# A change to a kernel

A Trainium2 kernel in Tile. Each change is traced through the code before it is run; then its result is given, and at the end why.

## The inputs

From the reference program:

~~~python
D_MODEL = 1024
BATCH = 1
SEQ = 256
DEPTH = 2
GRID_W = 64
MEM_LEN = 256
HEAD_DIM = 64
Q_BLOCK = 128
ROPE_THETA = 10000.0
LN_EPS = 1e-5
RMS_EPS = 1e-6
NA_HEADS = 4
NA_ROWS = 8
NA_COLS = 16
GQA_HEADS = 8
GQA_KV_HEADS = 2
GQA_GROUP = GQA_HEADS // GQA_KV_HEADS
MLA_HEADS = 4
MLA_Q_RANK = 256
MLA_KV_RANK = 128
MLA_NOPE = 64
MLA_ROPE = 32
MLA_V = 64
N_BRANCH = 3
A_WIDTH = NA_HEADS * HEAD_DIM
B_WIDTH = GQA_HEADS * HEAD_DIM
C_WIDTH = MLA_HEADS * MLA_V
IN_SPLITS = (A_WIDTH, A_WIDTH, A_WIDTH,
             B_WIDTH, GQA_KV_HEADS * HEAD_DIM, GQA_KV_HEADS * HEAD_DIM,
             MLA_Q_RANK, MLA_KV_RANK, MLA_ROPE,
             N_BRANCH * D_MODEL)
IN_COLS = sum(IN_SPLITS)
MEM_HEADS = 4
MEM_HEAD_DIM = D_MODEL // MEM_HEADS
D_FF = ((8 * D_MODEL // 3 + 127) // 128) * 128
N_EXPERTS = 8
TOP_K = 2
N_DENSE = (DEPTH + 1) // 2
N_MOE = DEPTH // 2
ALPHA = (2 * DEPTH) ** 0.25
BETA = (8 * DEPTH) ** -0.25
ATT_HEADS = D_MODEL // HEAD_DIM
MAX_REACH = 2048
def setup_inputs(seed=0):
    out = dict(first_inputs(seed))
    for name, value in second_inputs(seed + 1).items():
        if name != "x":
            out[name + "_2"] = value
    return out
def setup_inputs(seed=0):
    import zlib
    import numpy as np
    out = dict(_drawn_inputs(seed))
    spreads = {}
    factors = {'na_rpb': 2.83,
     'gqa_q_norm': 8.0,
     'gqa_k_norm': 8.0,
     'mla_q_norm': 4.377,
     'mla_kv_norm': 3.814,
     'ssm_a_re_2': 200.0,
     'ssm_glu_b_2': 8.0,
     'ssm_a_im_2': 30.76,
     'ssm_log_dt_2': 34.648,
     'ssm_b_re_2': 42.792,
     'ssm_b_im_2': 42.856,
     'ssm_c_re_2': 43.44,
     'ssm_c_im_2': 42.568}
    for name, (base, spread) in spreads.items():
        noise = np.random.default_rng([zlib.crc32(name.encode()), seed]).standard_normal(out[name].shape)
        drawn = base * np.exp(spread * noise) if base else spread * noise
        out[name] = jnp.asarray(drawn.astype(out[name].dtype))
    for name, factor in factors.items():
        out[name] = (out[name] * factor).astype(out[name].dtype)
    return out
~~~

## The kernel

This version passes the check below. Parts that the changes do not touch are left out, as marked.

~~~python
import math
from contextlib import ExitStack, contextmanager
import numpy as np
import concourse.bass as bass
import concourse.tile as tile
from concourse import mybir
from concourse.bass import ds, ts
F32 = mybir.dt.float32
F32R = mybir.dt.float32r
I32 = mybir.dt.int32
AF = mybir.ActivationFunctionType
ALU = mybir.AluOpType
AX = mybir.AxisListType
PSUM = bass.MemoryType.PSUM
P = 128
T = 256
D = 1024
DEPTH = 2
ALPHA = (2 * DEPTH) ** 0.25
LN_EPS = 1e-5
RMS_EPS = 1e-6
D_FF = 2816
# ... lines 23 to 28 stand in the diff
C_PRE = 118
C_PSC = 134
# ... lines 31 to 34 left out
        self.at = [(x, k) for x in xs for k in range(x[0].shape[1])]
# ... lines 36 to 43 left out
class Net:
    def __init__(self, ctx, tc, I):
        self.tc, self.nc, self.I = tc, tc.nc, I
        nc = self.nc
        E = ctx.enter_context
        self.const = E(tc.tile_pool(name="const", bufs=1))
        self.raw = E(tc.tile_pool(name="raw", bufs=RAW))
        self.wh = E(tc.tile_pool(name="wh", bufs=WHL))
        self.wl = E(tc.tile_pool(name="wl", bufs=WHL))
# ... lines 53 to 60 stand in the diff
            nc.sync.dma_start(t, I[n])
            self.cst[n] = t
        self.ident = self.cst["ident"]
        self.pp = self.cst["pp"]
    @contextmanager
    def phase(self, name):
        with self.tc.tile_pool(name=name, bufs=1, reuse_waits="tile") as p:
# ... lines 68 to 75 stand in the diff
        t = self.keep.tile([P, n], F32, tag=tag, name=tag, bufs=bufs)
        src = bass.AP(tensor=row.tensor, offset=row.offset, ap=[[0, P], [1, n]])
# ... lines 78 to 100 stand in the diff
        for a in range(0, kb, step):
            b = min(kb, a + step)
            nc.scalar.copy(H[:, a:b], raw[:, a:b])
            nc.vector.tensor_tensor(L[:, a:b], raw[:, a:b], H[:, a:b].bitcast(F32), op=ALU.subtract)
        return H, L
    def split(self, src, H, L, scale=None):
        nc = self.nc
        if scale is None:
            nc.scalar.copy(H, src)
            nc.vector.tensor_tensor(L, src, H.bitcast(F32), op=ALU.subtract)
        else:
            nc.scalar.activation(H, src, AF.Copy, scale=scale)
            nc.vector.scalar_tensor_tensor(L, src, scale, H.bitcast(F32), op0=ALU.mult, op1=ALU.subtract)
    def mm3(self, ps, sH, sL, mH, mL, first, last, skip=False):
        mm = self.nc.tensor.matmul
        mm(ps, sH, mH, start=first, stop=False, skip_group_check=skip)
        mm(ps, sL, mH, start=False, stop=False, skip_group_check=skip)
        mm(ps, sH, mL, start=False, stop=last, skip_group_check=skip)
    def xT(self, kb, tag, bufs=1):
        pool = self.act
        if tag == "x":
            pool, bufs = self.keep, 2
# ... lines 123 to 145 stand in the diff
    def feat_mm(self, x, w, c0, outs, name="w", bank=False):
        n = len(outs) - 1
        kb = w.shape[0] // P
        for a in range(0, kb, 4):
            b = min(kb, a + 4)
            H, L = self.wtile(w[a * P:b * P, c0:c0 + P * len(outs)], name)
# ... lines 152 to 155 left out
    def transpose_to(self, src, x, k0, half, nblk, gcol=None, bcol=None, scale=None):
        nc = self.nc
        xH, xL = x
# ... lines 159 to 179 left out
    def layer_norm(self, r, idx, half, x):
        nc, v = self.nc, self.nc.vector
        st = self.sm.tile([P, 2, 6], F32, tag="ln_st", name="ln_st")
        mv = self.sm.tile([P, 2], F32, tag="ln_mv", name="ln_mv")
        rs = self.sm.tile([P, 1], F32, tag="ln_rs", name="ln_rs")
        nb = self.sm.tile([P, 1], F32, tag="ln_nb", name="ln_nb")
        for c in range(2):
            v.bn_stats(st[:, c], r[:, ts(c, 512)])
# ... lines 188 to 195 stand in the diff
        v = self.nc.vector
        for c in range(2):
            sl = ts(c, 512)
# ... lines 199 to 206 stand in the diff
        return [self.keep.tile([P, D], F32, tag=f"h{t}", name=f"h{t}", bufs=1) for t in range(2)]
    def embed(self):
        nc = self.nc
        self.h = self.new_h()
        x = self.xT(8, "x")
        rs = [self.rtile(), self.rtile()]
        for t in range(2):
            nc.sync.dma_start(rs[t], self.I["x"][ts(t, P), :])
            self.layer_norm(rs[t], 0, t, x)
        self.affine(rs, 0, self.h)
        return x
    def residual(self, x, w, idx, scale=1.0):
        r = [self.rtile(), self.rtile()]
        def evac(c):
            def f(t, ps):
                self.nc.vector.scalar_tensor_tensor(r[t][:, ts(c, 512)], self.h[t][:, ts(c, 512)], ALPHA, ps,
# ... lines 223 to 247 stand in the diff
            src, scale = pr, 1.0
        v.tensor_reduce(mx, src, axis=AX.X, op=ALU.max)
        v.tensor_scalar(ng, mx, -scale, None, op0=ALU.mult)
        for i in range(2):
            nc.scalar.activation(pr[:, i], src[:, i], AF.Exp, scale=scale, bias=ng[:, i:i + 1],
# ... lines 253 to 259 stand in the diff
        pT = self.act.tile([P, 2, T], F32, tag="pT", name="pT", bufs=4)
        tp = self.tps()
        for t in range(2):
            for kb in range(t + 1 if causal else 2):
                nc.tensor.transpose(tp[:, kb * T + t * P:kb * T + t * P + P], pr[:, t, ts(kb, P)], self.ident)
        if causal:
            nc.scalar.copy(pT[:, 0], tp[:, :T])
            nc.scalar.copy(pT[:, 1, P:], tp[:, T + P:])
        else:
# ... lines 269 to 275 stand in the diff
            mm(o, vs[i][0], pTs[i][:, 0], start=True, stop=False, skip_group_check=True)
            if causal:
                mm(o[:, P:], vs[i][1], pTs[i][:, 1, P:], start=False, stop=True, skip_group_check=True)
            else:
                mm(o, vs[i][1], pTs[i][:, 1], start=False, stop=True, skip_group_check=True)
        return ps[:, :T]
    def rope(self, dst, src, cos, sin, half, tmp):
        v = self.nc.vector
        n = src.shape[1]
        c = cos.unsqueeze(1).to_broadcast([P, n, half])
        s = sin.unsqueeze(1).to_broadcast([P, n, half])
        a, b = src[:, :, :half], src[:, :, half:]
        t1, t2 = tmp[:, 0], tmp[:, 1]
        v.tensor_tensor(t1, a, s, op=ALU.mult)
        v.tensor_tensor(t2, b, s, op=ALU.mult)
        v.tensor_tensor(dst[:, :, :half], a, c, op=ALU.mult)
        v.tensor_tensor(dst[:, :, half:], b, c, op=ALU.mult)
        v.tensor_tensor(dst[:, :, :half], dst[:, :, :half], t2, op=ALU.subtract)
        v.tensor_tensor(dst[:, :, half:], dst[:, :, half:], t1, op=ALU.add)
# ... lines 295 to 299 left out
    def hybrid(self, x, l):
        nc, v, act = self.nc, self.nc.vector, self.act
        I = self.I
# ... lines 303 to 312 left out
        qkT = act.tile([P, 4, T], F32, tag="naqk", name="naqk")
        self.lin_feat(x, w, 0, 512, lambda b, ps: nc.scalar.copy(qkT[:, b], ps), name="wna")
        z = [act.tile([P, 1440], F32, tag=f"z{t}", name=f"z{t}") for t in range(2)]
        def ev(c0, n):
            def f(t, ps):
                if n > 256:
                    nc.scalar.copy(z[t][:, c0:c0 + n // 2], ps[:, :n // 2])
                    nc.vector.tensor_copy(z[t][:, c0 + n // 2:c0 + n], ps[:, n // 2:])
# ... lines 321 to 339 stand in the diff
            return [f[t][:, h * 64:h * 64 + 64] for t in range(2)]
        za = [z[t][:, 0:256] for t in range(2)]
        zv = [z[t][:, 896:1024] for t in range(2)]
        na = [[(qkT[64 * i:64 * i + 64, b], qkT[64 * i:64 * i + 64, 2 + b], hv(za, 2 * b + i)) for i in range(2)]
# ... lines 344 to 346 left out
        kb = act.tile([P, T], F32, tag="kb", name="kb")
# ... lines 348 to 398 left out
        for t in range(2):
# ... lines 400 to 404 left out
            for src, dst in ((qc[t], qcT), (kc[t], kcT)):
                tp = self.tps()
                for h in range(4):
                    nc.tensor.transpose(tp[:96, ts(h, P)], src[:, h], self.ident)
                nc.scalar.copy(dst[:, :, ts(t, P)], tp[:96].rearrange("p (b q) -> p b q", q=P))
# ... lines 410 to 467 stand in the diff
        nc, act = self.nc, self.act
# ... lines 469 to 475 stand in the diff
                s = self.sm.tile([P, T], F32, tag="sil", name="sil", bufs=2)
                nc.scalar.activation(s, ps[:, :T], AF.Silu)
                nc.vector.tensor_tensor(s, s, ps[:, T:], op=ALU.mult)
                self.split(s, hid[0][:, 2 * c + j], hid[1][:, 2 * c + j])
        return self.residual(hid, self.I["ffn_w_down"][0], 3 + 3 * l)
    def route(self, x):
        nc, v, act = self.nc, self.nc.vector, self.act
        I = self.I
        rr = act.tile([P, 8, NE], F32, tag="rtr", name="rtr")
        nc.sync.dma_start(rr, I["moe_router"][0].rearrange("(k p) e -> p k e", p=P))
        H = act.tile([P, 8, NE], F32R, tag="rth", name="rth")
        L = act.tile([P, 8, NE], F32R, tag="rtl", name="rtl")
        self.split(rr, H, L)
        ps = self.mmps("lg")
# ... lines 490 to 499 left out
        mx = [small(f"rmx{i}", [P, 2]) for i in range(2)]
# ... lines 501 to 513 left out
        v.tensor_tensor(d, mx[1], mx[0], op=ALU.subtract)
# ... lines 515 to 518 left out
        self.gate = small("rgate")
        self.mask = small("rmask")
        v.tensor_tensor(self.gate, oh[0], b3(d), op=ALU.mult)
        v.tensor_tensor(eq, oh[1], b3(e), op=ALU.mult)
        v.tensor_tensor(self.gate, self.gate, eq, op=ALU.add)
        v.tensor_tensor(self.mask, oh[0], oh[1], op=ALU.add)
        ps = self.mmps("pos")
        mm = nc.tensor.matmul
        up, on = self.cst["upper"], self.cst["ones"]
# ... lines 528 to 540 left out
        I = self.I
        mm = nc.tensor.matmul
# ... lines 543 to 546 left out
        sl = self.cst["iota128"]
# ... lines 548 to 566 left out
    def expert(self, e, xg, pt, acc):
        nc, v, act = self.nc, self.nc.vector, self.act
        mm = nc.tensor.matmul
        wgu, wd = self.I["moe_w_gu"][0, e], self.I["moe_w_down"][0, e]
        tp = self.tps("pT")
# ... lines 572 to 577 left out
        nc.scalar.copy(ps_, tp[:, :256].rearrange("p (t s) -> p t s", s=P))
        gs = self.sm.tile([P, 1], F32, tag="gslot", name="gslot", bufs=2)
        v.tensor_copy(gs, tp[:, 256:257])
# ... lines 581 to 587 stand in the diff
                    for k in range(2):
                        self.mm3(ps[:, :n], xg[0][:, a + k], xg[1][:, a + k], H[:, k], L[:, k],
# ... lines 590 to 592 left out
            v.tensor_tensor(s[:, :n], s[:, :n], pg[:, :n], op=ALU.mult)
            tp = self.tps("eT")
            nb = n // P
            for k in range(nb):
# ... lines 597 to 603 stand in the diff
                H, L = self.wtile(wd[a * P:b * P, ts(c, 512)], "wd")
                for k in range(a, b):
                    self.mm3(py[c], hid[0][:, k], hid[1][:, k], H[:, k - a], L[:, k - a], k == 0, k == 21)
        for c in range(2):
            yh = act.tile([P, 512], F32R, tag="yh", name="yh")
# ... lines 609 to 619 stand in the diff
            self.cst[n] = act.tile(list(a.shape), F32, name=n)
            nc.sync.dma_start(self.cst[n], a)
        self.route(x)
        hs = [self.keep.tile([P, 2, D], F32R, tag="x" + q, name="hs" + q, bufs=2) for q in "hl"]
        self.hs = [[a[:, t] for t in range(2)] for a in hs]
        acc = self.h
# ... lines 626 to 637 stand in the diff
    def pre_norm(self, l):
        nc, v = self.nc, self.nc.vector
        x = self.xT(8, "x")
        for t in range(2):
            r = self.rtile()
            ss = self.sm.tile([P, 1], F32, tag="pn_s", name="pn_s")
            rs = self.sm.tile([P, 1], F32, tag="pn_r", name="pn_r")
# ... lines 645 to 650 left out
    def post_norm(self, x, w, l, out=None):
        nc, v = self.nc, self.nc.vector
        gg = [self.bcast(self.I["post_norm_2"][l, ts(c, 512)], 512, n) for c, n in enumerate(("lngt", "lnbt"))]
        ps = {}
# ... lines 655 to 661 stand in the diff
            rs = self.sm.tile([P, 1], F32, tag="po_r", name="po_r")
# ... lines 663 to 666 left out
            for c in range(2):
                sl = ts(c, 512)
# ... lines 669 to 695 left out
    def ssm_prepare(self):
        nc, v, act = self.nc, self.nc.vector, self.act
        I = self.I
        S = [P, 16]
        rot = self.rotp
# ... lines 701 to 745 left out
        re, im, ct, t1 = small("ss_re"), small("ss_im"), small("ss_ct"), small("ss_t1")
        v.scalar_tensor_tensor(im, sn, 2.0, cs, op0=ALU.mult, op1=ALU.mult)
        v.scalar_tensor_tensor(ct, sn, -2.0, sn, op0=ALU.mult, op1=ALU.mult)
        v.scalar_tensor_tensor(re, ct, 1.0, em, op0=ALU.add, op1=ALU.mult)
# ... lines 750 to 765 left out
        for p0 in range(0, 16, 8):
# ... lines 767 to 773 left out
            c0, c1 = self.cmat[:, 0, q8], self.cmat[:, 1, q8]
            tt(c0, cm[0], krb, ALU.mult)
            tt(t5, cm[1], kib, ALU.mult)
            tt(c0, c0, t5, ALU.subtract)
            tt(t5, cm[0], kib, ALU.mult)
            tt(c1, cm[1], krb, ALU.mult)
            v.scalar_tensor_tensor(c1, c1, -1.0, t5, op0=ALU.mult, op1=ALU.subtract)
# ... lines 781 to 787 stand in the diff
            phb, plb = (a[:, q4:q4 + 2].unsqueeze(2).to_broadcast(B) for a in (ph, pl))
# ... lines 789 to 795 left out
            for j, off in ((1, 0.0), (0, 0.25)):
# ... lines 797 to 799 left out
                tt(g, f, g, ALU.subtract)
                v.tensor_scalar(g, g, 0.4999999, -0.4999999, op0=ALU.min, op1=ALU.max)
                nc.scalar.activation(self.rot[:, j, q4:q4 + 2], g, AF.Sin, scale=2 * math.pi)
        self.nsin = rot.tile([P, 16], F32, name="nsin")
# ... lines 804 to 818 stand in the diff
                c = self.rot[:, 0, p, :HT].unsqueeze(1).to_broadcast(B)
                s = self.rot[:, 1, p, :HT].unsqueeze(1).to_broadcast(B)
                m1, m2, z = (act.tile([P, 2, T], F32, tag=n, name=n, bufs=b)
                             for n, b in (("sm1", 5), ("sm2", 2), ("smz", 2)))
                bq, q1, q2, qz = (a.rearrange("p (j t) -> p j t", t=HT) for a in
# ... lines 824 to 831 stand in the diff
                    if h:
                        ini = self.sm.tile([P, 2], F32, tag="sini", name="sini")
                        e = h * HT - 1
                        v.tensor_scalar(ini, z[:, :, e], self.rot[:, 0, p, HT:HT + 1], None, op0=ALU.mult)
# ... lines 836 to 840 left out
                    for j in range(2):
                        v.tensor_tensor_scan(z[:, j, ts(h, HT)], r, m1[:, j, ts(h, HT)], init[j],
# ... lines 843 to 858 stand in the diff
        self.nc.vector.scalar_tensor_tensor(dst, s, 1.0, ps, op0=ALU.add, op1=ALU.mult)
    def even(self, x):
        nc, v, act = self.nc, self.nc.vector, self.act
        I = self.I
        w = I["even_w_in_2"][0]
        re = self.load_tok("rope_e", pool=act)
# ... lines 865 to 913 stand in the diff
            v.tensor_tensor(t2, t2, y, op=ALU.mult)
            nc.scalar.activation(t2, t2, AF.Tanh, scale=math.sqrt(2 / math.pi))
            v.scalar_tensor_tensor(y, t2, 1.0, y, op0=ALU.add, op1=ALU.mult)
            gx = self.xT(4, "sgx")
# ... lines 918 to 920 left out
            def glu(b, ps):
                s = self.sm.tile([P, T], F32, tag="sil", name="sil", bufs=2)
                nc.scalar.activation(s, ps, AF.Tanh, scale=0.5, bias=hb[:, b:b + 1])
                v.scalar_tensor_tensor(s, s, 1.0, y[:, b], op0=ALU.add, op1=ALU.mult)
# ... lines 925 to 930 stand in the diff
        I = self.I
# ... lines 932 to 948 left out
            m = self.sm.tile([P, T], F32, tag="sil", name="pmx", bufs=2)
# ... lines 950 to 953 left out
        self.lin_feat(x, w, 0, 2048, pool, name="wou")
        gs = act.tile([P, 16, T], F32, tag="ogs", name="ogs")
        self.lin_feat(x, w, 2048, 2048, lambda b, ps: self.silu2(gs[:, b], ps), name="wog")
        yx = self.xT(16, "oy")
        for g in range(4):
            def ev(b, ps, g=g):
                b = 4 * g + b
                s = self.sm.tile([P, T], F32, tag="sil", name="sil", bufs=2)
                v.scalar_tensor_tensor(s, ps, self.pp[:, C_PSC + b:C_PSC + b + 1], gs[:, b],
                                       op0=ALU.mult, op1=ALU.mult)
                self.split(s, yx[0][:, b], yx[1][:, b], 0.5)
            self.lin_feat((mixed[0][:, 4 * g:4 * g + 4], mixed[1][:, 4 * g:4 * g + 4]), I["pool_w_2"][0, g], 0, 512,
# ... lines 966 to 981 stand in the diff
            with self.phase("even"):
                self.even(self.pre_norm(0))
        with self.phase("odd"):
# ... lines 985 to 991 left out
    I = {n: a[n] for n in (
        "w_in", "gqa_q_norm", "gqa_k_norm", "mla_w_uq", "mla_w_ukv", "w_proj_a", "w_proj_b", "w_proj_c", "w_out",
        "mem_wq", "mem_wkv", "mem_wo", "ffn_w_gu", "ffn_w_down", "moe_router", "moe_w_gu", "moe_w_down",
        "post_norm_2", "even_w_in_2", "even_w_out_2", "ssm_glu_w_2", "odd_w_in_2", "pool_w_2", "odd_w_out_2")}
# ... lines 996 to 1008 left out
    c0 = np.clip(c - 8, 0, 48)
# ... lines 1010 to 1038 left out
    mult = (dl <= 128).astype(int) + (dl % 4 == 0) + (dl % 16 == 0)
    mult = np.where(dl >= 0, mult, 0)
# ... lines 1041 to 1056 left out
    arrays, I = {}, {}
    for n, v in layout(inputs).items():
        arrays[f"in_{n}_dram"] = v
        I[n] = nc.dram_tensor(f"in_{n}_dram", v.shape, mybir.dt.from_np(v.dtype), kind="ExternalInput").ap()
# ... lines 1061 to 1065 left out
~~~

## The check

Each version is built for the chip and then run in the instruction-level simulator with its race detector on. The run must end, and the outputs must be finite and agree with the reference within bounds. A version can fail by a data race, a semaphore race, a deadlock, NaN or inf, wrong values, a read of memory that it has not written, or a refusal by the build. The simulator fills memory that was never written with NaN and refuses most reads of bytes that still belong to an earlier tile. Tile gives a tile its slot at its first write; tiles of one tag take their slots in the order in which the code first writes them, while other ready work may be reordered; a deadlock over slots is found when the kernel is built.

## Change 1, to the kernel above

~~~diff
--- before.py
+++ after.py
@@ -23,6 +23,12 @@
 NE = 8
 NEG = -1e30
 RAW, WHL = 6, 4
+def AFF(nc):
+    return nc.vector
+def SSE(nc):
+    return nc.gpsimd
+def NRM(nc):
+    return nc.gpsimd
 HT = 128
 C_LNG, C_LNB = 0, 56
 C_MQ, C_MKV = 112, 116
@@ -53,8 +59,9 @@
         self.keep = E(tc.tile_pool(name="keep", bufs=1))
         self.act = None
         self.sm = E(tc.tile_pool(name="sm", bufs=2))
-        self.pm = E(tc.tile_pool(name="pm", bufs=5, space=PSUM))
-        self.pt = E(tc.tile_pool(name="pt", bufs=3, space=PSUM))
+        self.pm = E(tc.tile_pool(name="pm", bufs=3, space=PSUM))
+        self.pt = E(tc.tile_pool(name="pt", bufs=2, space=PSUM))
+        self.ready = {}
         self.cst = {}
         for n in ("ident", "pp"):
             t = self.const.tile(list(I[n].shape), F32, name=n)
@@ -68,8 +75,8 @@
             old, self.act = self.act, p
             yield p
             self.act = old
-    def mmps(self, name="ps"):
-        return self.pm.tile([P, 512], F32, tag="ps", name=name)
+    def mmps(self, name="ps", tag="ps"):
+        return self.pm.tile([P, 512], F32, tag=tag, name=name)
     def tps(self, name="tp"):
         return self.pt.tile([P, 512], F32, tag="tp", name=name)
     def bcast(self, row, n, tag, bufs=1):
@@ -78,23 +85,32 @@
         self.nc.sync.dma_start(t, src)
         return t
     def rsqrt(self, out, var, n, eps, scale=1.0):
-        nc, v = self.nc, self.nc.vector
+        v = self.nc.vector
         ve = self.sm.tile([P, n], F32, tag="rs_v", name="rs_v", bufs=3)
         t = self.sm.tile([P, n], F32, tag="rs_t", name="rs_t", bufs=3)
         v.tensor_scalar(ve, var, scale, eps, op0=ALU.mult, op1=ALU.add)
         v.tensor_scalar(t.bitcast(I32), ve.bitcast(I32), 1, None, op0=ALU.arith_shift_right)
         v.tensor_scalar(out.bitcast(I32), t.bitcast(I32), -1, 0x5F375A86, op0=ALU.mult, op1=ALU.add)
+        v.tensor_scalar(ve, ve, -0.5, None, op0=ALU.mult)
         for _ in range(3):
-            v.tensor_tensor(t, out, out, op=ALU.mult)
-            v.tensor_tensor(t, t, ve, op=ALU.mult)
-            v.tensor_scalar(t, t, -0.5, 1.5, op0=ALU.mult, op1=ALU.add)
-            v.tensor_tensor(out, out, t, op=ALU.mult)
+            if n == 1:
+                v.scalar_tensor_tensor(t, out, out, ve, op0=ALU.mult, op1=ALU.mult)
+            else:
+                v.tensor_tensor(t, out, out, op=ALU.mult)
+                v.tensor_tensor(t, t, ve, op=ALU.mult)
+            v.scalar_tensor_tensor(out, t, 1.5, out, op0=ALU.add, op1=ALU.mult)
+    def fetch(self, src, name="w"):
+        k, n = src.shape
+        raw = self.raw.tile([P, k // P, n], F32, tag="raw", name=f"{name}_r")
+        self.nc.sync.dma_start(raw, src.rearrange("(k p) c -> p k c", p=P))
+        return raw
     def wtile(self, src, name="w"):
         nc = self.nc
         k, n = src.shape
         kb = k // P
-        raw = self.raw.tile([P, kb, n], F32, tag="raw", name=f"{name}_r")
-        nc.sync.dma_start(raw, src.rearrange("(k p) c -> p k c", p=P))
+        raw = self.ready.pop((src.tensor.name, src.offset), None)
+        if raw is None:
+            raw = self.fetch(src, name)
         H = self.wh.tile([P, kb, n], F32R, tag="wh", name=f"{name}_h")
         L = self.wl.tile([P, kb, n], F32R, tag="wl", name=f"{name}_l")
         step = max(1, 1024 // n)
@@ -123,23 +139,33 @@
         H = pool.tile([P, kb, T], F32R, tag=tag + "h", name=tag + "h", bufs=bufs)
         L = pool.tile([P, kb, T], F32R, tag=tag + "l", name=tag + "l", bufs=bufs)
         return H, L
-    def lin_tok(self, x, w, c0, n, evac, halves=(0, 1), name="w"):
+    def lin_tok(self, x, w, c0, n, evac, name="w", tag="ps", lag=False):
         xH, xL = x[0], x[1]
         kb = w.shape[0] // P
-        step = 2
-        ps = {h: self.mmps() for h in halves}
-        for a in range(0, kb, step):
-            b = min(kb, a + step)
-            H, L = self.wtile(w[a * P:b * P, c0:c0 + n], name)
-            for h in halves:
-                for k in range(a, b):
-                    self.mm3(ps[h][:, :n], xH[:, k, ts(h, P)], xL[:, k, ts(h, P)], H[:, k - a], L[:, k - a],
-                             k == 0, k == kb - 1)
-        for h in halves:
+        steps = list(range(0, kb, 2))
+        ps = [self.mmps(tag=tag) for _ in range(2)]
+        tail = steps[-WHL:] if lag else []
+        late = []
+        def go(h, a, H, L):
+            for k in range(a, min(kb, a + 2)):
+                self.mm3(ps[h][:, :n], xH[:, k, ts(h, P)], xL[:, k, ts(h, P)], H[:, k - a], L[:, k - a],
+                         k == 0, k == kb - 1)
+        for a in steps:
+            H, L = self.wtile(w[a * P:min(kb, a + 2) * P, c0:c0 + n], name)
+            go(0, a, H, L)
+            if a in tail:
+                late.append((1, a, H, L))
+            else:
+                go(1, a, H, L)
+        if lag:
+            evac(0, ps[0][:, :n])
+        for q in late:
+            go(*q)
+        for h in range(1 if lag else 0, 2):
             evac(h, ps[h][:, :n])
-    def lin_feat(self, x, w, c0, n, evac, name="w"):
+    def lin_feat(self, x, w, c0, n, evac, name="w", tag="ps"):
         for c in range(0, n, 2 * P):
-            ps = self.mmps()
+            ps = self.mmps(tag=tag)
             self.feat_mm(x, w, c0 + c, [ps[:, ts(i, T)] for i in range(2)], name, bank=True)
             for i in range(2):
                 evac(c // P + i, ps[:, ts(i, T)])
@@ -188,8 +214,8 @@
         v.bn_aggr(mv, st.rearrange("p a b -> p (a b)"))
         self.rsqrt(rs, mv[:, 1:2], 1, LN_EPS)
         v.scalar_tensor_tensor(nb, mv[:, 0:1], -1.0, rs, op0=ALU.mult, op1=ALU.mult)
-        for c in range(2):
-            nc.scalar.activation(r[:, ts(c, 512)], r[:, ts(c, 512)], AF.Identity, scale=rs, bias=nb)
+        nc.scalar.activation(r[:, :512], r[:, :512], AF.Identity, scale=rs, bias=nb)
+        v.tensor_scalar(r[:, 512:], r[:, 512:], rs, nb, op0=ALU.mult, op1=ALU.add)
         if x is not None:
             self.transpose_to(r, x, 0, half, 8, gcol=C_LNG + 8 * idx, bcol=C_LNB + 8 * idx)
     def affine(self, rs, idx, hs):
@@ -199,8 +225,8 @@
             g = self.bcast(self.I["lng"][idx, sl], 512, "lngt")
             b = self.bcast(self.I["lnb"][idx, sl], 512, "lnbt")
             for r, h in zip(rs, hs):
-                v.tensor_tensor(h[:, sl], r[:, sl], g, op=ALU.mult)
-                v.tensor_tensor(h[:, sl], h[:, sl], b, op=ALU.add)
+                AFF(self.nc).tensor_tensor(h[:, sl], r[:, sl], g, op=ALU.mult)
+                AFF(self.nc).tensor_tensor(h[:, sl], h[:, sl], b, op=ALU.add)
     def rtile(self):
         return self.keep.tile([P, D], F32, tag="rt", name="rt", bufs=2)
     def new_h(self):
@@ -223,25 +249,26 @@
                                                     op0=ALU.mult, op1=ALU.add)
             return f
         for c in range(2):
-            self.lin_tok(x, w, c * 512, 512, evac(c), name="wres")
+            self.lin_tok(x, w, c * 512, 512, evac(c), name="wres", lag=(c == 1))
         xo = self.xT(8, "x")
         for t in range(2):
             self.layer_norm(r[t], idx, t, xo)
         self.affine(r, idx, self.h)
         return xo
     def att_scores(self, q, k):
-        ps = self.mmps("sc")
+        ps = self.mmps("sc", "sc")
         n = len(q)
         for t in range(2):
             for j in range(n):
                 self.nc.tensor.matmul(ps[:, ts(t, T)], q[j][:, ts(t, P)], k[j], start=(j == 0), stop=(j == n - 1))
         return ps
-    def att_probs(self, ps, scale, bias=None):
+    def att_probs(self, ps, scale, bias=None, pr=None):
         nc, v = self.nc, self.nc.vector
-        pr = self.act.tile([P, 2, T], F32, tag="pr", name="pr", bufs=2)
-        mx = self.sm.tile([P, 2], F32, tag="mx", name="mx", bufs=3)
-        ng = self.sm.tile([P, 2], F32, tag="ng", name="ng", bufs=3)
-        sm = self.sm.tile([P, 2], F32, tag="sm", name="sm", bufs=3)
+        if pr is None:
+            pr = self.act.tile([P, 2, T], F32, tag="pr", name="pr", bufs=4)
+        mx = self.sm.tile([P, 2], F32, tag="mx", name="mx", bufs=4)
+        ng = self.sm.tile([P, 2], F32, tag="ng", name="ng", bufs=4)
+        sm = self.sm.tile([P, 2], F32, tag="sm", name="sm", bufs=4)
         src = ps.rearrange("p (i k) -> p i k", k=T)
         if bias is not None:
             v.scalar_tensor_tensor(pr, src, scale, bias, op0=ALU.mult, op1=ALU.add)
@@ -253,7 +280,7 @@
                                  accum_out=sm[:, i:i + 1])
         v.reciprocal(sm, sm)
         for i in range(2):
-            v.tensor_scalar(pr[:, i], pr[:, i], sm[:, i:i + 1], None, op0=ALU.mult)
+            NRM(nc).tensor_scalar(pr[:, i], pr[:, i], sm[:, i:i + 1], None, op0=ALU.mult)
         return pr
     def att_pT(self, pr, causal=False):
         nc = self.nc
@@ -269,7 +296,7 @@
             nc.scalar.copy(pT, tp.rearrange("p (k q) -> p k q", q=T))
         return pT
     def att_pv(self, vs, pTs, causal=False):
-        ps = self.mmps("pv")
+        ps = self.mmps("pv", "sc")
         mm = self.nc.tensor.matmul
         for i in range(2):
             o = ps[64 * i:64 * i + 64, :T]
@@ -321,19 +348,19 @@
                 else:
                     nc.scalar.copy(z[t][:, c0:c0 + n], ps)
             return f
+        self.lin_tok(x, w, 512, 512, ev(0, 512), name="wb")
         self.lin_tok(x, w, 1024, 512, ev(512, 512), name="wb")
-        self.lin_tok(x, w, 512, 512, ev(0, 512), name="wb")
         self.lin_tok(x, w, 1536, 416, ev(1024, 416), name="wc")
-        yT = self.xT(8, "y")
+        yT = self.xT(8, "x")
         def attend(pairs, y0, scale, bias=None):
             for b, hs in enumerate(pairs):
                 pTs = []
                 for i, (q, k, _) in enumerate(hs):
-                    bt = None
+                    pr = None
                     if bias is not None:
-                        bt = act.tile([P, 2, T], F32, tag="nab", name="nab", bufs=2)
-                        nc.sync.dma_start(bt, bias[2 * b + i].rearrange("(t q) k -> q t k", q=P))
-                    pTs.append(self.att_pT(self.att_probs(self.att_scores([q], [k]), scale, bt)))
+                        pr = act.tile([P, 2, T], F32, tag="pr", name="nab", bufs=4)
+                        nc.sync.dma_start(pr, bias[2 * b + i].rearrange("(t q) k -> q t k", q=P))
+                    pTs.append(self.att_pT(self.att_probs(self.att_scores([q], [k]), scale, pr, pr)))
                 o = self.att_pv([vv for _, _, vv in hs], pTs)
                 self.split(o, yT[0][:, y0 + b], yT[1][:, y0 + b])
         def hv(f, h):
@@ -410,58 +437,70 @@
         ml = [[(qcT[:, 2 * b + i], kcT[:, 2 * b + i], [vc[t][:, 2 * b + i] for t in range(2)]) for i in range(2)]
               for b in range(2)]
         attend(ml, 6, 96 ** -0.5)
-        gt = {}
-        def gates(c):
-            for br in range(3):
-                for t in range(2):
-                    gt[br, c, t] = act.tile([P, 512], F32, tag=f"gt{t}", name=f"gt{t}", bufs=3)
-                self.lin_tok(x, w, 1952 + 1024 * br + 512 * c, 512,
-                             lambda t, ps, c=c, br=br: nc.scalar.activation(gt[br, c, t], ps, AF.Tanh, scale=0.5),
-                             name="wg")
-        mg = [self.rtile(), self.rtile()]
-        mx = self.xT(8, "x")
-        for c in range(2):
-            gates(c)
-            for br, (nm, k0, kn) in enumerate((("w_proj_a", 0, 2), ("w_proj_b", 2, 4), ("w_proj_c", 6, 2))):
-                def ev_p(t, ps, br=br, c=c):
-                    g = gt[br, c, t]
-                    if br == 0:
-                        v.scalar_tensor_tensor(mg[t][:, ts(c, 512)], g, 1.0, ps, op0=ALU.add, op1=ALU.mult)
-                    else:
-                        v.scalar_tensor_tensor(g, g, 1.0, ps, op0=ALU.add, op1=ALU.mult)
-                        v.tensor_tensor(mg[t][:, ts(c, 512)], mg[t][:, ts(c, 512)], g, op=ALU.add)
-                self.lin_tok((yT[0][:, k0:k0 + kn], yT[1][:, k0:k0 + kn]), I[nm][l], 512 * c, 512, ev_p, name="wp")
+        gt, mg, mx = {}, [], []
+        def gates(br, c):
             for t in range(2):
-                self.transpose_to(mg[t][:, ts(c, 512)], mx, 4 * c, t, 4, scale=0.5)
+                gt[br, c, t] = act.tile([P, 512], F32, tag=f"gt{t}", name=f"gt{t}", bufs=3)
+            self.lin_tok(x, w, 1952 + 1024 * br + 512 * c, 512,
+                         lambda t, ps: nc.scalar.activation(gt[br, c, t], ps, AF.Tanh, scale=0.5), name="wg")
+        def project(br, nm, k0, kn, c):
+            def ev_p(t, ps):
+                g, m = gt[br, c, t], mg[t][:, ts(c, 512)]
+                if br == 0:
+                    v.scalar_tensor_tensor(m, g, 1.0, ps, op0=ALU.add, op1=ALU.mult)
+                else:
+                    v.scalar_tensor_tensor(g, g, 1.0, ps, op0=ALU.add, op1=ALU.mult)
+                    v.tensor_tensor(m, m, g, op=ALU.add)
+            self.lin_tok((yT[0][:, k0:k0 + kn], yT[1][:, k0:k0 + kn]), I[nm][l], 512 * c, 512, ev_p, name="wp", tag="sc")
+        for br, (nm, k0, kn) in enumerate((("w_proj_a", 0, 2), ("w_proj_b", 2, 4), ("w_proj_c", 6, 2))):
+            gates(br, 0)
+            gates(br, 1)
+            if not mg:
+                mg.extend((self.rtile(), self.rtile()))
+            if br == 2:
+                mx = self.xT(8, "x")
+            for c in range(2):
+                project(br, nm, k0, kn, c)
+                if br == 2:
+                    for t in range(2):
+                        self.transpose_to(mg[t][:, ts(c, 512)], mx, 4 * c, t, 4, scale=0.5)
         return self.residual(mx, I["w_out"][l], 1 + 3 * l)
-    def memory_kv(self, l):
-        nc, act = self.nc, self.act
-        memx = self.xT(8, "mem")
-        for t in range(2):
-            m = self.rtile()
-            nc.sync.dma_start(m, self.I["mem"][ts(t, P), :])
-            self.transpose_to(m, memx, 0, t, 8)
-        w = self.I["mem_wkv"][l]
-        self.kmT = act.tile([P, 8, T], F32, tag="kmT", name="kmT")
-        self.vm = act.tile([P, 2, D], F32, tag="vm", name="vm")
-        self.lin_feat(memx, w, 0, D, lambda b, ps: nc.scalar.copy(self.kmT[:, b], ps), name="wmk")
-        for c in range(2):
-            self.lin_tok(memx, w, D + 512 * c, 512,
-                         lambda t, ps, c=c: nc.scalar.copy(self.vm[:, t, ts(c, 512)], ps), name="wmv")
-    def memory_attention(self, x, l):
+    def mem_x(self, tag):
+        x = self.xT(8, tag)
+        m = self.act.tile([P, 2, D], F32, tag="mraw", name="mraw")
+        self.nc.sync.dma_start(m, self.I["mem"].rearrange("(t p) c -> p t c", p=P))
+        for t in range(2):
+            self.transpose_to(m[:, t], x, 0, t, 8)
+        return x
+    def memory_k(self, l, memx, part):
+        if part == 0:
+            self.kmT = self.kvp.tile([P, 8, T], F32, tag="kmT", name="kmT")
+        k = self.kmT
+        self.lin_feat(memx, self.I["mem_wkv"][l], 256 * part, 256,
+                      lambda b, ps: self.nc.scalar.copy(k[:, 2 * part + b], ps), name="wmk")
+    def memory_v(self, l, memx, c):
+        if c == 0:
+            self.vm = self.kvp.tile([P, 2, D], F32, tag="vm", name="vm")
+        vm = self.vm
+        self.lin_tok(memx, self.I["mem_wkv"][l], D + 512 * c, 512,
+                     lambda t, ps: self.nc.scalar.copy(vm[:, t, ts(c, 512)], ps), name="wmv")
+    def memory_attention(self, x, l, memx):
         nc, act = self.nc, self.act
         I = self.I
+        self.memory_v(l, memx, 0)
         qT = act.tile([P, 8, T], F32, tag="qmT", name="qmT")
         self.lin_feat(x, I["mem_wq"][l], 0, D, lambda b, ps: nc.scalar.copy(qT[:, b], ps), name="wmq")
-        yT = self.xT(8, "y")
+        yT = self.xT(8, "x")
+        pTs = [self.att_pT(self.att_probs(self.att_scores([qT[:, 2 * h + j] for j in range(2)],
+                                                          [self.kmT[:, 2 * h + j] for j in range(2)]), 1.0 / 16))
+               for h in range(4)]
+        self.memory_v(l, memx, 1)
         for h in range(4):
-            pT = self.att_pT(self.att_probs(self.att_scores([qT[:, 2 * h + j] for j in range(2)],
-                                                            [self.kmT[:, 2 * h + j] for j in range(2)]), 1.0 / 16))
-            ps = self.mmps("pv")
+            ps = self.mmps("pv", "sc")
             for j in range(2):
                 for kb in range(2):
                     nc.tensor.matmul(ps[:, ts(j, T)], self.vm[:, kb, h * 256 + j * P:h * 256 + j * P + P],
-                                     pT[:, kb], start=(kb == 0), stop=(kb == 1))
+                                     pTs[h][:, kb], start=(kb == 0), stop=(kb == 1))
             self.split(ps.rearrange("p (j q) -> p j q", q=T), yT[0][:, 2 * h:2 * h + 2], yT[1][:, 2 * h:2 * h + 2])
         return self.residual(yT, I["mem_wo"][l], 2 + 3 * l)
     def ffn(self, x, l):
@@ -469,7 +508,7 @@
         w = self.I["ffn_w_gu"][0]
         hid = self.xT(22, "hid")
         for c in range(11):
-            pss = [self.mmps("gu"), self.mmps("gu")]
+            pss = [self.mmps("gu"), self.mmps("gu", "sc")]
             for i in range(2):
                 self.feat_mm(x, w, D_FF * i + 256 * c, [ps[:, ts(i, T)] for ps in pss], "wgu")
             for j, ps in enumerate(pss):
@@ -581,7 +620,7 @@
         hid = [act.tile([P, 22, P], F32R, tag=f"eh{q}", name=f"eh{q}") for q in "hl"]
         for c in range(6):
             n = min(512, D_FF - 512 * c)
-            pa, pg = self.mmps("ea"), self.mmps("eg")
+            pa, pg = self.mmps("ea"), self.mmps("eg", "sc")
             for ps, c0 in ((pa, 512 * c), (pg, D_FF + 512 * c)):
                 for a in range(0, 8, 2):
                     H, L = self.wtile(wgu[a * P:(a + 2) * P, c0:c0 + n], "we")
@@ -597,7 +636,7 @@
                 nc.tensor.transpose(tp[:, ts(k, P)], s[:, ts(k, P)], self.ident)
             self.split(tp[:, :n].rearrange("p (k t) -> p k t", t=P), hid[0][:, 4 * c:4 * c + nb],
                        hid[1][:, 4 * c:4 * c + nb])
-        py = [self.mmps("ey"), self.mmps("ey")]
+        py = [self.mmps("ey"), self.mmps("ey", "sc")]
         for a in range(0, 22, 2):
             b = min(22, a + 2)
             for c in range(2):
@@ -609,11 +648,11 @@
             yl = act.tile([P, 512], F32R, tag="yl", name="yl")
             self.split(py[c], yh, yl, gs)
             for t in range(2):
-                o = self.mmps("eo")
+                o = self.mmps("eo", "sc")
                 mm(o, ps_[:, t], yh, start=True, stop=False)
                 mm(o, ps_[:, t], yl, start=False, stop=True)
                 v.tensor_tensor(acc[t][:, ts(c, 512)], acc[t][:, ts(c, 512)], o, op=ALU.add)
-    def moe(self, x, l, between=None):
+    def moe(self, x, l, between):
         nc, v, act = self.nc, self.nc.vector, self.act
         for n in ("iota8", "iota128", "upper", "ones"):
             a = self.I[n]
@@ -626,12 +665,19 @@
         for t in range(2):
             self.split(self.h[t], self.hs[0][t], self.hs[1][t])
             v.tensor_scalar(self.h[t], self.h[t], ALPHA, None, op0=ALU.mult)
-        self.experts(acc, 0)
-        if between is not None:
-            between()
+        wgu = self.I["moe_w_gu"][0, 0]
+        early = self.rotp.tile([P, 4, 2, 512], F32, tag="rot", name="early")
+        for i in range(4):
+            src = wgu[2 * i * P:(2 * i + 2) * P, :512]
+            nc.sync.dma_start(early[:, i], src.rearrange("(k p) c -> p k c", p=P))
+            self.ready[src.tensor.name, src.offset] = early[:, i]
+        kept, self.ready = self.ready, {}
         n = nc.values_load(self.cmax[0:1, 0:1], min_val=0, max_val=T)
         with self.tc.If(n > P):
             self.experts(acc, P)
+        self.ready = kept
+        self.experts(acc, 0)
+        between()
         for t in range(2):
             self.layer_norm(acc[t], 3 + 3 * l, t, None)
         self.affine(acc, 3 + 3 * l, acc)
@@ -655,7 +701,7 @@
         for c in range(2):
             def ev(t, p, c=c):
                 ps[t, c] = p
-            self.lin_tok(x, w, 512 * c, 512, ev, name="wpo")
+            self.lin_tok(x, w, 512 * c, 512, ev, name="wpo", tag=("ps", "sc")[c], lag=(c == 1))
         for t in range(2):
             s = self.rtile()
             ss = self.sm.tile([P, 2], F32, tag="po_s", name="po_s")
@@ -781,7 +827,7 @@
         W = HT + 1
         iot = act.tile([P, W], F32, tag="ssio", name="ssio")
         nc.sync.dma_start(iot, I["iota256"][:, :W])
-        self.rot = rot.tile([P, 2, 16, W], F32, name="rot")
+        self.rot = rot.tile([P, 2, 16, W], F32, tag="rot", name="rot")
         for q4 in range(0, 16, 2):
             B = [P, 2, W]
             it = iot.unsqueeze(1).to_broadcast(B)
@@ -804,15 +850,16 @@
         v.tensor_scalar(self.nsin, self.rot[:, 1, :, HT], -1.0, None, op0=ALU.mult)
     def ssm(self, u):
         nc, v, act = self.nc, self.nc.vector, self.act
-        mm = nc.tensor.matmul
+        mm, g = nc.tensor.matmul, SSE(nc)
         NH = T // HT
         B = [P, 2 * NH, HT]
+        zs = []
         for po in range(4):
-            zs = []
+            del zs[:]
             for pq in range(4):
                 p = 4 * po + pq
                 rows = slice(32 * pq, 32 * pq + 32)
-                ps = self.mmps("bu")
+                ps = self.mmps("bu", "sc")
                 for j in range(2):
                     mm(ps[:, ts(j, T)], self.bmat[rows, po, j], u[rows, po], start=True, stop=True,
                        tile_position=(32 * pq, 0))
@@ -824,8 +871,8 @@
                                   (ps, *(a.rearrange("p j t -> p (j t)") for a in (m1, m2, z))))
                 v.tensor_tensor(q1, bq, c, op=ALU.mult)
                 v.tensor_tensor(q2, bq, s, op=ALU.mult)
-                v.tensor_tensor(m1[:, 0], m1[:, 0], m2[:, 1], op=ALU.add)
-                v.tensor_tensor(m1[:, 1], m1[:, 1], m2[:, 0], op=ALU.subtract)
+                g.tensor_tensor(m1[:, 0], m1[:, 0], m2[:, 1], op=ALU.add)
+                g.tensor_tensor(m1[:, 1], m1[:, 1], m2[:, 0], op=ALU.subtract)
                 r = self.decay[:, p:p + 1].to_broadcast([P, HT])
                 init = [0.0, 0.0]
                 for h in range(NH):
@@ -843,16 +890,19 @@
                                              op0=ALU.mult, op1=ALU.add)
                 v.tensor_tensor(q1, qz, c, op=ALU.mult)
                 v.tensor_tensor(q2, qz, s, op=ALU.mult)
-                v.tensor_tensor(m1[:, 0], m1[:, 0], m2[:, 1], op=ALU.subtract)
-                v.tensor_tensor(m1[:, 1], m1[:, 1], m2[:, 0], op=ALU.add)
+                g.tensor_tensor(m1[:, 0], m1[:, 0], m2[:, 1], op=ALU.subtract)
+                g.tensor_tensor(m1[:, 1], m1[:, 1], m2[:, 0], op=ALU.add)
                 zs.append(m1)
-            ps = self.mmps("sy")
+                if pq < 3:
+                    yield
+            ps = self.mmps("sy", "sc")
             for j in range(2):
                 for pq in range(4):
                     mm(ps[32 * pq:32 * pq + 32, :T], self.cmat[:, j, 4 * po + pq], zs[pq][:, j],
                        start=(j == 0), stop=(j == 1), skip_group_check=True, tile_position=(0, 32 * pq))
             v.scalar_tensor_tensor(u[:, po], u[:, po], self.pp[:, C_D + po:C_D + po + 1], ps[:, :T],
                                    op0=ALU.mult, op1=ALU.add)
+            yield
     def silu2(self, dst, ps):
         s = self.sm.tile([P, T], F32, tag="sil", name="sil", bufs=2)
         self.nc.scalar.activation(s, ps, AF.Tanh, scale=0.5)
@@ -865,49 +915,41 @@
         bias = self.load_tok("dil_bias", pool=act)
         y = act.tile([P, 4, T], F32, tag="su", name="su")
         self.lin_feat(x, w, 4096, 512, lambda b, ps: nc.scalar.copy(y[:, b], ps), name="weu")
+        qkT = [act.tile([P, 8, T], F32, tag=n, name=n) for n in ("eqT", "ekT")]
+        vv = act.tile([P, 2, D], F32, tag="ev", name="ev")
+        gs = act.tile([P, 4, T], F32, tag="egs", name="egs")
         with self.phase("ssm"):
             self.bmat = self.act.tile([P, 4, 2, P], F32, tag="ssb", name="ssb")
             nc.sync.dma_start(self.bmat, I["ssm_b"])
-            self.ssm(y)
-        qkT = [act.tile([P, 8, T], F32, tag=n, name=n) for n in ("eqT", "ekT")]
-        for i in range(2):
-            z = [self.rtile(), self.rtile()]
+            pairs = self.ssm(y)
+            def step(n):
+                for _ in range(n):
+                    next(pairs, None)
+            for i in range(2):
+                z = [self.rtile(), self.rtile()]
+                for c in range(2):
+                    self.lin_tok(x, w, D * i + 512 * c, 512,
+                                 lambda t, ps: nc.scalar.copy(z[t][:, ts(c, 512)], ps), name="weq")
+                    step(2)
+                for t in range(2):
+                    h3 = z[t].rearrange("p (h d) -> p h d", d=64)
+                    tmp = act.tile([P, 2, 16, 8], F32, tag="etmp", name="etmp")
+                    self.rope(h3[:, :, :16], h3[:, :, :16], re[:, t, :8], re[:, t, 8:], 8, tmp)
+                    for a in range(0, 8, 4):
+                        tp = self.tps()
+                        for b in range(4):
+                            nc.tensor.transpose(tp[:, ts(b, P)], z[t][:, ts(a + b, P)], self.ident)
+                        nc.scalar.copy(qkT[i][:, a:a + 4, ts(t, P)], tp.rearrange("p (b q) -> p b q", q=P))
             for c in range(2):
-                self.lin_tok(x, w, D * i + 512 * c, 512,
-                             lambda t, ps, z=z, c=c: nc.scalar.copy(z[t][:, ts(c, 512)], ps), name="weq")
-            for t in range(2):
-                h3 = z[t].rearrange("p (h d) -> p h d", d=64)
-                tmp = act.tile([P, 2, 16, 8], F32, tag="etmp", name="etmp")
-                self.rope(h3[:, :, :16], h3[:, :, :16], re[:, t, :8], re[:, t, 8:], 8, tmp)
-                for a in range(0, 8, 4):
-                    tp = self.tps()
-                    for b in range(4):
-                        nc.tensor.transpose(tp[:, ts(b, P)], z[t][:, ts(a + b, P)], self.ident)
-                    nc.scalar.copy(qkT[i][:, a:a + 4, ts(t, P)], tp.rearrange("p (b q) -> p b q", q=P))
+                self.lin_tok(x, w, 2 * D + 512 * c, 512,
+                             lambda t, ps: nc.scalar.copy(vv[:, t, ts(c, 512)], ps), name="wev")
+                step(2)
+            self.lin_feat(x, w, 4608, 512, lambda b, ps: self.silu2(gs[:, b], ps), name="wegs")
+            step(16)
         qT, kT = qkT
-        gs = act.tile([P, 4, T], F32, tag="egs", name="egs")
-        self.lin_feat(x, w, 4608, 512, lambda b, ps: self.silu2(gs[:, b], ps), name="wegs")
-        vv = act.tile([P, 2, D], F32, tag="ev", name="ev")
-        for c in range(2):
-            self.lin_tok(x, w, 2 * D + 512 * c, 512,
-                         lambda t, ps, c=c: nc.scalar.copy(vv[:, t, ts(c, 512)], ps), name="wev")
         mx = self.xT(8, "x")
         smx = self.xT(4, "smx")
-        with self.phase("eatt"):
-            ga = {}
-            def gate(b, ps):
-                ga[b] = self.act.tile([P, T], F32, tag="ega", name="ega", bufs=4)
-                self.silu2(ga[b], ps)
-            for b in range(8):
-                if b % 2 == 0:
-                    self.lin_feat(x, w, 3072 + P * b, 256, lambda i, ps, b=b: gate(b + i, ps), name="wega")
-                pTs = [self.att_pT(self.att_probs(self.att_scores([qT[64 * i:64 * i + 64, b]], [kT[64 * i:64 * i + 64, b]]),
-                                                  0.125, bias), True) for i in range(2)]
-                o = self.att_pv([[vv[:, t, 64 * (2 * b + i):64 * (2 * b + i) + 64] for t in range(2)]
-                                 for i in range(2)], pTs, True)
-                m = self.sm.tile([P, T], F32, tag="sil", name="sil", bufs=2)
-                v.scalar_tensor_tensor(m, o, 0.5, ga[b], op0=ALU.mult, op1=ALU.mult)
-                self.split(m, mx[0][:, b], mx[1][:, b])
+        with self.phase("glu"):
             t2 = self.act.tile([P, 4, T], F32, tag="sg", name="sg")
             nc.scalar.activation(t2, y, AF.Square)
             v.tensor_scalar(t2, t2, 0.044715, 1.0, op0=ALU.mult, op1=ALU.add)
@@ -925,6 +967,22 @@
                 v.tensor_tensor(s, s, gs[:, b], op=ALU.mult)
                 self.split(s, smx[0][:, b], smx[1][:, b], 0.125)
             self.lin_feat(gx, I["ssm_glu_w_2"][0], 0, 512, glu, name="wglu")
+        with self.phase("eatt"):
+            ga = {}
+            def gate(b, ps):
+                ga[b] = self.act.tile([P, T], F32, tag="ega", name="ega", bufs=4)
+                self.silu2(ga[b], ps)
+            for b in range(8):
+                pTs = [self.att_pT(self.att_probs(self.att_scores([qT[64 * i:64 * i + 64, b]],
+                                                                  [kT[64 * i:64 * i + 64, b]]), 0.125, bias), True)
+                       for i in range(2)]
+                if b % 2 == 0:
+                    self.lin_feat(x, w, 3072 + P * b, 256, lambda i, ps: gate(b + i, ps), name="wega")
+                o = self.att_pv([[vv[:, t, 64 * (2 * b + i):64 * (2 * b + i) + 64] for t in range(2)]
+                                 for i in range(2)], pTs, True)
+                m = self.sm.tile([P, T], F32, tag="sil", name="sil", bufs=2)
+                v.scalar_tensor_tensor(m, o, 0.5, ga[b], op0=ALU.mult, op1=ALU.mult)
+                self.split(m, mx[0][:, b], mx[1][:, b])
         self.post_norm(Cat(mx, smx), I["even_w_out_2"][0], 0)
     def odd(self, x, out):
         nc, v, act = self.nc, self.nc.vector, self.act
@@ -966,16 +1024,26 @@
                           ev, name="wpl")
         self.post_norm(yx, I["odd_w_out_2"][0], 1, out)
     def run(self, out):
-        x = self.embed()
-        for l in range(DEPTH):
-            with self.phase(f"hyb{l}"):
-                x = self.hybrid(x, l)
-            with self.phase(f"mem{l}"):
-                self.memory_kv(l)
-                x = self.memory_attention(x, l)
-            if l == 0:
-                with self.phase("ffn"):
-                    x = self.ffn(x, l)
+        with self.phase("kv") as self.kvp:
+            with self.phase("start"):
+                memx = self.mem_x("x")
+                x = self.embed()
+                for i in range(4):
+                    self.memory_k(0, memx, i)
+            for l in range(DEPTH):
+                with self.phase(f"hyb{l}"):
+                    x = self.hybrid(x, l)
+                with self.phase(f"mem{l}"):
+                    memx = self.mem_x("mem")
+                    with self.phase("matt"):
+                        x = self.memory_attention(x, l, memx)
+                    if l == 0:
+                        for i in range(2):
+                            self.memory_k(1, memx, i)
+                        with self.phase("ffn"):
+                            x = self.ffn(x, l)
+                        for i in range(2, 4):
+                            self.memory_k(1, memx, i)
         with self.phase("rot") as self.rotp:
             with self.phase("moe"):
                 self.moe(x, l, self.ssm_prepare)
~~~

### Trace

1. Hunks in diff order.
- Helpers `AFF`, `SSE`, `NRM` choose Vector or GpSimd.
- PSUM pools: `pm` 5→3 with tags "ps" and "sc"; `pt` 3→2; `self.ready` added.
- `rsqrt` is refolded; `fetch` is split from `wtile`.
- `lin_tok` loses `halves`, gains `tag` and `lag`; `lin_feat` gains `tag`.
- `layer_norm`: half goes to Vector. `att_probs` takes `pr`; scores and PV use "sc".
- `hybrid`: `yT` takes keep tag "x"; gates and projections are reordered.
- Memory: `mem_x`, `memory_k`, `memory_v`, pool `kvp`.
- `ffn`/`expert`: second bank from "sc". `moe`: `early`, the If moved first.
- `rot` gets tag "rot". `ssm` becomes a generator; `even` interleaves it; `glu` precedes `eatt`; `run` nests phases.

2. PSUM count. Each tile is 512 fp32, one 2 KiB bank. "ps" 3 + "sc" 3 + "tp" 2 = 8 banks, and the Trainium skill's PSUM page gives 8 per partition. It fits exactly.

3. Tiles held at once. `post_norm` keeps all four results: c=0 takes two "ps", c=1 two "sc", of three each. `ffn` holds one of each. In `expert`, `py[1]` holds one "sc" while `eo` rotates over the other two; each `eo` is freed by its `v.tensor_tensor` into acc. `ssm` takes "bu" and "sy" from "sc" one at a time and holds none across a `yield`. The gather lines (548–566) are left out, so their count of "ps" tiles is not visible.

4. `lag`: can the four weight slots block? For kb=8, steps are 0,2,4,6 and `tail` is all four; four H and four L tiles stay live, with WHL=4. No further `wtile` is called before `go(*q)`. For kb=22, the first seven steps run both halves and release; the last four are held. For kb=12, two run and four are held. Half 1 still runs k ascending, `k == 0` first and `k == kb - 1` last, in its own bank. `evac(0, ...)` comes after half 0's stop, and the final loop starts at 1, so neither half is evacuated twice. Closed.

5. `rsqrt`. ve becomes -0.5·var; t = out·out·ve; `scalar_tensor_tensor(out, t, 1.5, out, op0=ALU.add, op1=ALU.mult)` gives out·(1.5 − 0.5·var·out²), the old Newton step. For n=1 the scalar operand is `out` itself, [P,1] fp32, legal on Vector. `ve` is scaled only after the seed `t` has read it. Values agree.

6. New engine operands. `NRM(nc).tensor_scalar(pr[:, i], ...)` has pr and sm in SBUF. `g.tensor_tensor(m1..., m2...)` works on SBUF tiles from `act`; the PSUM reads `q1 = bq * c` stay on `v`. So GpSimd's lack of PSUM access is respected. The new Vector `tensor_scalar(r, rs, nb)` has two fp32 pointer scalars, which the Trainium skill's VectorE page allows because their dtype is the same.

7. Bias in `pr`. The DMA fills a "pr" tile; `v.scalar_tensor_tensor(pr, src, scale, bias...)` then has out equal to in1, the identical element pattern, in place. Without a bias `pr` is None and a fresh tile is taken. Four bufs: one is consumed by `att_pT` before the rotation returns to it. Closed.

8. Tag "x", two slots A and B. Start: memx A, embed x B; `memory_k(0, memx, i)` reads A. Hybrid `yT` takes A after those reads. `mx` wants B: the last reader of x is `gates(2, 1)`, written before `mx = self.xT(8, "x")` is first written. Residual `xo` wants A: `yT` is last read by `project(2, ..., 1)`, earlier. Memory: `yT` takes B, `xo` takes A after the `wmq` reads. Each new slot's previous readers precede it in code order. No cycle.

9. `gt` has 3 slots per t. br=0 fills two; br=1 c=0 takes the third; br=1 c=1 needs br=0 c=0, read in `project(0, ..., 0)`, earlier. br=2 follows likewise. `mg` uses both "rt" slots until the transposes; residual's `r` is first written afterwards. `mg` is extended before the first `project`.

10. kmT and vm. Layer 0: parts 0..3 write blocks 2·part+b, that is 0..7, before hybrid. Layer 1: parts 0,1 come after layer 0's attention reads, parts 2,3 after ffn, all before mem1. vm: `memory_v(l, memx, 0)` creates it, c=1 fills columns 512..1023, and the PV loop comes after both. Four `pTs` are held with `pT` bufs=4. memx tag "mem" is allocated in the mem phase pool, outside matt and ffn, so it stays open for parts 2,3.

11. Space. Hybrid: yT's 16 KiB and nab's 4 KiB leave; kv's 16 KiB and two more pr tiles (4 KiB) enter: net 0. In ffn, kv 16384 + memh/meml 16384 + mraw 8192 + hid 45056 = 86016 bytes. Visible fixed pools: x 32768, h 8192, rt 8192, lngt/lnbt 4096, raw 24576, wh 16384, wl 16384 = 110592. The sum is 196608 against about 212992 usable, leaving 16384 for const and sm, whose printed tiles are small. During ssm the phase needs 10+4+4+4 = 22 KiB; the old eatt held pr 4, pT 8, ega 4, sg 4, sgx 8 = 28 KiB over the same even pool. It fits.

12. `early`. Key: tensor name and offset of `wgu[2iP:, :512]`; expert 0, c=0 asks for `wgu[a * P:(a + 2) * P, 0:512]`, a=0,2,4,6: the same four offsets, shape [P,2,512]. Could the If body consume them? `kept, self.ready = self.ready, {}` empties the table for it, then `self.ready = kept` restores it. Could `rot` overwrite early? It shares tag "rot", bufs=1, but is first written in `between()`, after `self.experts(acc, 0)` has read early. Experts at P before 0 only reorders additions into acc, which was scaled earlier.

13. `ssm` generator. Its body starts at the first `next`, inside phase "ssm", so `self.act` is that pool. Yields: 4·(3+1)=16. Steps: 8 in the q/k loops, 4 in the v loop, then `step(16)` finishes the remaining four and the end. All tiles are done before the phase closes. sm1 has 5 bufs: four in `zs` plus the next. `y` is complete before glu. The "rt" pair z of i=1 follows the transposes of i=0.

14. `eatt` and closures. Lambdas over z, c, b are called inside the same trip. `ga[b]` is written by `lin_feat` on even b, before the first read after `att_pv`; bufs=4 covers two pairs. Causal `att_pv` reads only `pT[:, 1, P:]`, which `att_pT` writes.

15. Removed names. `halves` and `memory_kv` have no printed caller left; callers in omitted lines cannot be checked.

16. Weighing: no printed line gives a fault. The riskiest new access is `early` sharing its slot with `rot` across the If, closed by `between()` following `self.experts(acc, 0)` and by the table swap. Residual doubt is the omitted users of "ps" and exact SBUF space. The forecast is a pass.

Verdict before the run: it passes the check (chance of passing: 83 in 100).

### Result

The version passed the check.

## Why change 1 passed

A near version deadlocked:

~~~text
DeadlockException: Deadlock detected!
Tile lngt_28620 (needed by I-28621, InstDMACopy from kernel.py::85) is waiting for a slot of tag 'lngt' (without tag= or offset=, a tile's tag is its name) of pool 'keep' (bufs=1); all of that tag's slots are held by lngt_26690.
Tile lnbt_28622 (needed by I-28623, InstDMACopy from kernel.py::85) is waiting for a slot of tag 'lnbt' (without tag= or offset=, a tile's tag is its name) of pool 'keep' (bufs=1); all of that tag's slots are held by lnbt_26692.
[cut]
~~~

From that version to this one:

~~~diff
--- before.py
+++ after.py
@@ -702,5 +702,5 @@
             def ev(t, p, c=c):
                 ps[t, c] = p
-            self.lin_tok(x, w, 512 * c, 512, ev, name="wpo")
+            self.lin_tok(x, w, 512 * c, 512, ev, name="wpo", tag=("ps", "sc")[c], lag=(c == 1))
         for t in range(2):
             s = self.rtile()
~~~

The riskiest place is `post_norm`: `ps[t, c] = p` keeps four PSUM results until both `lin_tok` calls are written, while `pm` has `bufs=3` per tag. With `tag=("ps", "sc")[c]` each call takes two of its tag's three slots.

The near version differs only in that call: no `tag`, no `lag`. All four results are then of tag "ps". Three slots hold both c=0 results and half 0 of c=1; half 1 of c=1 has no slot. Without `lag`, each step's H and L wait for `go(1, a, H, L)`. `WHL` is 4, and twelve blocks make six steps, so half 0 stops too. The normalising loop, which would free the banks and whose reads of `ps` stand in omitted lines, never gets its inputs.

The printed part of the message names only the later symptom: a `bcast` DMA waits for `lngt` and `lnbt`, still held by earlier tiles. Those are likely one `post_norm`'s `gg`, stuck behind the banks, blocking a later norm. The PSUM pair is not named in the printed part.

The rule that a tile takes a slot of its tag at its first write comes from the section on the check; the message shows only that a tag of a pool has `bufs` slots. By the code, the tag supplies the missing bank. `lag` alone, not run, would still need a fourth "ps" slot.

On a chip. No chip run of this version is shown, and a pass in the simulator leaves that open.

The trace in hindsight. The forecast was right. Step 3 decided it: "c=0 takes two "ps", c=1 two "sc", of three each" is the line whose absence deadlocked the near version; step 4's count of four held weight tiles supports it. Step 14's "reads only" holds for the second key block alone, since causal `att_pv` also reads `pT[:, 0]`, which `att_pT` writes too. The recount agrees: 3 + 3 + 2 = 8 banks, 86016 + 110592 = 196608 bytes, 16 yields with 12 stepped before `step(16)`. Step 4 did not run the sixteen-block case: eight steps, four run in full, four held. The pass settles the doubts left in steps 3, 11 and 15 over omitted users of the PSUM tag "ps", the space in const and sm, and omitted callers.

To carry over. When a PSUM pool is cut and split by tag, count for each tag the results that a caller such as `post_norm` keeps before its first reader, and check that the weight slots cannot fill while one result waits for a bank.
